# A change to a kernel

A Trainium2 kernel in raw Bass. Each change is traced through the code before it is run; then its result is given, and at the end why.

## The inputs

From the reference program:

~~~python
D_MODEL = 1024
BATCH = 1
SEQ = 256
DEPTH = 2
GRID_W = 64
CTX_LEN = 256
EPS = 1e-6
HEAD_DIM = 64
ATT_HEADS = D_MODEL // 128
ATT_KV_HEADS = ATT_HEADS // 4
ATT_GROUP = ATT_HEADS // ATT_KV_HEADS
WINDOW = 128
BLOCK = 128
ROPE_THETA = 10000.0
ATT_W = ATT_HEADS * HEAD_DIM
KV_W = ATT_KV_HEADS * HEAD_DIM
GLA_HEADS = D_MODEL // 256
GLA_DK = 64
GLA_DV = 64
GLA_LOWRANK = 16
GLA_TAU = 16.0
GLA_CHUNK = 64
GLA_KW = GLA_HEADS * GLA_DK
GLA_VW = GLA_HEADS * GLA_DV
CONV_CH = D_MODEL // 4
CONV_K = 3
MIX_W = ATT_W + GLA_VW + CONV_CH
IN_SIZES = (ATT_W, KV_W, KV_W, GLA_KW, GLA_KW, GLA_VW, GLA_VW, GLA_VW, GLA_LOWRANK, GLA_LOWRANK, CONV_CH, CONV_CH, CONV_CH)
IN_W = ATT_W + 2 * KV_W + 2 * GLA_KW + 3 * GLA_VW + 2 * GLA_LOWRANK + 3 * CONV_CH
D_FF = ((8 * D_MODEL // 3 + 127) // 128) * 128
N_EXPERTS = 8
TOP_K = 2
D_FF_EXPERT = D_FF // 2
N_DENSE = (DEPTH + 1) // 2
N_MOE = DEPTH // 2
kernel_name = 'hybrid_parallel_heads_dit_block'
F32 = jnp.float32
def setup_inputs(seed: int = 0) -> dict:
    key = jax.random.key(seed)
    ks = jax.random.split(key, 24)
    D = D_MODEL
    nrm = lambda k, shape, s: jax.random.normal(k, shape, F32) * s
    return {
        'x': nrm(ks[0], (BATCH, SEQ, D), 1.0),
        'c': nrm(ks[1], (BATCH, D), 1.0),
        'ctx': nrm(ks[2], (BATCH, CTX_LEN, D), 1.0),
        'c_ctx': nrm(ks[3], (D,), 1.0),
        'w_mod': nrm(ks[4], (DEPTH, D, 6 * D), 0.5 * D ** -0.5),
        'b_mod': nrm(ks[5], (DEPTH, 6 * D), 0.02),
        'norm1_g': 1.0 + nrm(ks[6], (DEPTH, D), 0.05),
        'norm2_g': 1.0 + nrm(ks[7], (DEPTH, D), 0.05),
        'w_in': nrm(ks[8], (DEPTH, D, IN_W), D ** -0.5),
        'w_out': nrm(ks[9], (DEPTH, MIX_W, D), MIX_W ** -0.5),
        'attn_sink': nrm(ks[10], (DEPTH, ATT_HEADS), 0.5),
        'gla_w2_f': nrm(ks[11], (DEPTH, GLA_LOWRANK, GLA_KW), GLA_LOWRANK ** -0.5),
        'gla_b_f': nrm(ks[12], (DEPTH, GLA_KW), 0.5),
        'gla_w2_b': nrm(ks[13], (DEPTH, GLA_LOWRANK, GLA_KW), GLA_LOWRANK ** -0.5),
        'gla_b_b': nrm(ks[14], (DEPTH, GLA_KW), 0.5),
        'gla_norm_g': 1.0 + nrm(ks[15], (DEPTH, GLA_DV), 0.05),
        'conv_w': nrm(ks[16], (DEPTH, CONV_K, CONV_CH), CONV_K ** -0.5),
        'ffn_w_gu': nrm(ks[17], (N_DENSE, D, 2 * D_FF), D ** -0.5),
        'ffn_w_down': nrm(ks[18], (N_DENSE, D_FF, D), D_FF ** -0.5),
        'router_w': nrm(ks[19], (N_MOE, D, N_EXPERTS), D ** -0.5),
        'expert_w_gu': nrm(ks[20], (N_MOE, N_EXPERTS, D, 2 * D_FF_EXPERT), D ** -0.5),
        'expert_w_down': nrm(ks[21], (N_MOE, N_EXPERTS, D_FF_EXPERT, D), D_FF_EXPERT ** -0.5),
        'final_norm_g': 1.0 + nrm(ks[22], (D,), 0.05),
    }
def setup_inputs(seed=0):
    import zlib
    import numpy as np
    out = dict(_drawn_inputs(seed))
    spreads = {}
    factors = {'attn_sink': 27.296, 'gla_norm_g': 3.801}
    for name, (base, spread) in spreads.items():
        noise = np.random.default_rng([zlib.crc32(name.encode()), seed]).standard_normal(out[name].shape)
        drawn = base * np.exp(spread * noise) if base else spread * noise
        out[name] = __import__('jax').numpy.asarray(drawn.astype(out[name].dtype))
    for name, factor in factors.items():
        out[name] = (out[name] * factor).astype(out[name].dtype)
    return out
~~~

## The kernel

This version passes the check below. Parts that the changes do not touch are left out, as marked.

~~~python
from contextlib import ExitStack
import numpy as np
import concourse.bass as bass
from concourse import mybir
F32 = mybir.dt.float32
F32R = mybir.dt.float32r
I32 = mybir.dt.int32
U32 = mybir.dt.uint32
ALU = mybir.AluOpType
ACT = mybir.ActivationFunctionType
AX = mybir.AxisListType
P = 128
D = 1024
KT = D // P
CTX, LAT = 256, 256
T = CTX + LAT
NTT = T // P
EPS = 1e-6
LAYERS = 2
HEADS, HD = 8, 64
AT = HEADS * HD // P
CH = 64
NCH = T // CH
GT = 2
TAU = 16.0
FM = 16
FJ = 11
NE = 8
# ... lines 29 to 32 left out
H = 3
PROJ, OUT, BLOCK = FM + 8, KT, 2 * FJ + KT
M0 = 16
SQ0 = 4
LA, LK, LQ, AK, SB, SC, SX, AQ = 0, 1, 3, 5, 6, 8, 10, 12
def build(nc, d, out):
    ctx = ExitStack()
    with ctx:
# ... lines 41 to 53 left out
        reset = sb("reset", [P, T])
# ... lines 55 to 64 left out
        w2 = sb("w2", [CH, LAYERS, GT * P])
        gla_b = sb("gla_b", [P, LAYERS, 2, GT])
# ... lines 67 to 82 left out
        decay = sb("decay", [P, 2, GT * NCH])
        gss = sb("gss", [P, NTT * 8])
# ... lines 85 to 89 left out
        pick = sb("pick", [P, 2, 2, NE])
        region = ExitStack()
        hhi = sb("hhi", [P, KT, T], F32R, region)
# ... lines 93 to 99 stand in the diff
        gb, gkp, gk = sq, xn, hf
        region = ExitStack()
        fhi = sb("fhi", [P, FJ, T], F32R, region)
# ... lines 103 to 119 left out
        before = sb("before", [P, P], F32, region)
# ... lines 121 to 129 left out
        la = sb("la", [CH, T], F32, region)
        lk = sb("lk", [P, GT, T], F32, region)
        lq = sb("lq", [P, GT, T], F32, region)
# ... lines 133 to 137 left out
        vt = sb("vt", [P, NTT, 384], F32, region)
        gate = sb("gate", [P, NTT, 512], F32, region)
        part = ExitStack()
        state = sb("state", [P, 2, NCH + 1, GT * CH], F32, part)
        am = sb("am", [P, 2, 4 * P], F32, part)
        go = sb("go", [P, NTT, 512], F32, part)
        part.close()
        asc = sb("asc", [P, 3072], F32, region)
        akz = sb("akz", [P, 2, T], F32, region)
        region.close()
# ... lines 148 to 153 stand in the diff
        rt2 = asc[:, 1024:2048]
        ps = ctx.enter_context(nc.psum_tensor("ps", [P, 8, 512], F32))
        def sem(name):
            return ctx.enter_context(nc.semaphore(name))
        def sems(name, n):
            return [sem(f"{name}{i}") for i in range(n)]
        landed = sems("landed", R)
        hi_ready = sem("hi_ready")
        lo_ready = sem("lo_ready")
        split_used = sem("split_used")
        mod_done = sem("mod_done")
        modrow_out = sem("modrow_out")
        modT_done = sem("modT_done")
        mod_out = sem("mod_out")
        c_done = sem("c_done")
        c_hi = sem("c_hi")
        const_in = sem("const_in")
        x_in = sem("x_in")
        c_in = sem("c_in")
        init_done = sem("init_done")
        gain_ready = sem("gain_ready")
        sq_ready = sem("sq_ready")
        sumsq_done = sem("sumsq_done")
        rs_ready = sem("rs_ready")
        hf_ready = sem("hf_ready")
        hhi_done = sem("hhi_done")
        hlo_done = sem("hlo_done")
# ... lines 181 to 189 stand in the diff
        abs_done = sems("abs_done", LAYERS)
        sp_ready = sems("sp_ready", LAYERS)
        d_ready = sems("d_ready", LAYERS)
        e_ready = sems("e_ready", LAYERS)
        e_used = sems("e_used", LAYERS)
        kt_done = sems("kt_done", LAYERS)
        kt_out = sems("kt_out", LAYERS)
        dec_ready = sems("dec_ready", LAYERS)
# ... lines 198 to 202 left out
        o_out = sems("o_out", LAYERS)
# ... lines 204 to 214 left out
        pT_out = sems("pT_out", LAYERS)
        pv_done = sems("pv_done", LAYERS)
        esk_ready = sems("esk_ready", LAYERS)
# ... lines 218 to 229 stand in the diff
        flo_ready = sems("flo_ready", LAYERS)
        down_done = sems("down_done", LAYERS)
        down_out = sems("down_out", LAYERS)
        lg_done = sem("lg_done")
        topd_ready = sem("topd_ready")
        tope_ready = sem("tope_ready")
        lgT_done = sem("lgT_done")
        lgT_out = sem("lgT_out")
# ... lines 238 to 261 left out
        def proj_units(l):
            fm = [("fm", l, m) for m in range(FM)]
            return (fm[:5] + [("tv", l, i) for i in range(4)] + fm[5:10] + [("tg", l, i) for i in range(4)]
                    + fm[10:])
        START = mods(0, 0, M0)
# ... lines 267 to 275 left out
        PROJ_STAGE = [proj0, proj_units(1)]
# ... lines 277 to 279 left out
        V_PROJ = [len(START), len(stream0) + 2 * BLOCK]
# ... lines 281 to 361 left out
        def split_hi(act, v, cols, i=None):
            slot = v % R
            if i is None:
                act.wait_ge(landed[slot], 16 * (v // R + 1))
                if v >= H:
                    act.wait_ge(split_used, v - H + 1)
            else:
                act.wait_ge(landed[slot], i * (16 * BLOCK // R) + 16 * (v // R + 1))
                act.wait_ge(split_used, i * BLOCK + (v - H + 1))
            nc.scalar.activation(whi[:, v % H, 0:cols], raw[:, slot, 0:cols], ACT.Copy).then_inc(hi_ready, 1)
        def split_lo(dve, v, cols, i=None):
            dve.wait_ge(hi_ready, v + 1 if i is None else i * BLOCK + (v + 1))
            nc.vector.tensor_tensor(wlo[:, v % H, 0:cols], raw[:, v % R, 0:cols],
                                    whi[:, v % H, 0:cols].bitcast(F32), ALU.subtract).then_inc(lo_ready, 1)
        def x_ready(eng, n, k):
            if n == 0:
                if k == 0:
                    eng.wait_ge(x_in, 16)
            elif n in (1, 3):
                eng.wait_ge(x_mixed[n // 2], k + 1)
            elif n == 2:
                eng.wait_ge(down_out[0], 1 + KT + k + 1)
            else:
                eng.wait_ge(x_last, k + 1)
# ... lines 386 to 391 stand in the diff
            return CTX if l else 0
        def att_tiles(l):
# ... lines 394 to 398 left out
        def gla_reads(l):
            return range(2 if l else 0, NTT)
        @block.tensor
        def _(pe):
            def mod_unit(v):
# ... lines 404 to 413 left out
                for kk in range(2):
                    k = 2 * (q % 4) + kk
                    for w in (whi, wlo):
                        mm = nc.tensor.matmul(ps[0:4, 7, :], c_split[:, k, :], w[:, v % H, kk * 512:(kk + 1) * 512],
                                              start=(k == 0 and w is whi), stop=(k == KT - 1 and w is wlo))
                mm.then_inc(split_used, 1)
            turned = [0]
            def mod_turns(n):
                for g in range(turned[0], n):
# ... lines 423 to 427 left out
                    for m in range(4):
                        mm = nc.tensor.transpose(ps[:, MOD_BANK(g), 4 * m:4 * m + 4],
                                                 modrow[0:4, g % 2, m * P:(m + 1) * P], ident[0:4, 0:4])
                    mm.then_inc(modT_done, 1)
# ... lines 432 to 436 left out
            def fm_tile(v, outp, xh, xl, nk, norm=None):
                s = v % H
                for k in range(nk):
                    if norm is not None:
                        pe.wait_ge(hlo_done, KT * norm + k + 1)
                    mm = three(outp, whi[:, s, k * P:(k + 1) * P], wlo[:, s, k * P:(k + 1) * P],
# ... lines 443 to 448 left out
            def projection(l):
                def fm(v, f):
                    c0 = q_col(l) if f not in (LA, LK, LK + 1, AK) else 0
                    pe.wait_ge(lo_ready, v + 1)
                    if SX <= f - 2 < AQ:
                        pe.wait_ge(cx_out[l], f - 2 - SX + 1)
                    elif f >= 2:
                        pe.wait_ge(fm_out[l], f - 1 - (AQ - SX if f - 2 >= AQ else 0))
                    fm_tile(v, ps[:, f % 2, c0:T], lambda k: hhi[:, k, c0:T], lambda k: hlo[:, k, c0:T],
                            KT, norm=2 * l if f == LA else None).then_inc(split_used, 1)
                def tm(v, i, n, t0):
                    pe.wait_ge(lo_ready, v + 1)
                    s = v % H
                    for kk in range(2):
                        k = 2 * i + kk
                        for t in range(t0, NTT):
# ... lines 465 to 469 left out
                            mm = nc.tensor.matmul(o, hl, wh, start=False, stop=(k == KT - 1))
                    mm.then_inc(split_used, 1)
                for n, (kind, _l, m) in enumerate(PROJ_STAGE[l]):
# ... lines 473 to 478 stand in the diff
                        if m == 0:
                            pe.wait_ge(v_out[l], NTT)
# ... lines 481 to 483 left out
            def gla(l):
                reads = list(gla_reads(l))
                n_u = n_at = n_o = 0
# ... lines 487 to 509 stand in the diff
                    if dr == 0:
                        pe.wait_ge(zeroed[l], 1)
# ... lines 512 to 517 stand in the diff
                            for h in range(4):
                                p, hh = h // 2, h % 2
                                mm = nc.tensor.matmul(
                                    ps[CH * hh:CH * hh + CH, (6, 4)[n_u % 2], (2 * c + p) * CH:(2 * c + p + 1) * CH],
                                    gkt[:, t, c, h * CH:(h + 1) * CH], vt[:, t, P + h * CH:P + (h + 1) * CH],
                                    start=True, stop=True)
                        mm.then_inc(u_done[l], 1)
# ... lines 525 to 530 stand in the diff
                            mm = nc.tensor.matmul(ps[:, n_at % 2, 2 * p * P:2 * (p + 1) * P],
                                                  gkp[:, p, t * P:(t + 1) * P], gqp[:, :, p, t * P:(t + 1) * P],
                                                  start=True, stop=True)
                        mm.then_inc(at_done[l], 1)
                        n_at += 1
                        if l == 0:
# ... lines 537 to 542 stand in the diff
                        bank = 2 + n_o % 2
                        for h in range(4):
                            pv0 = P + h // 2 * P
# ... lines 546 to 548 left out
                        for ci, c in enumerate(gla_chunks(dr)):
                            for h in range(4):
                                p, hh = h // 2, h % 2
                                o0 = h * P + hh * CH
                                mm = nc.tensor.matmul(
# ... lines 554 to 557 left out
                        mm.then_inc(o_done[l], 1)
# ... lines 559 to 562 left out
                pe.wait_ge(st_ready[l], 4 * NTT)
                for f in range(GT):
                    for n, t in enumerate(reads):
                        mm = nc.tensor.transpose(ps[:, 4 + f, t * P:(t + 1) * P],
                                                 gb[:, n // 2, (n % 2) * 256 + f * P:(n % 2) * 256 + (f + 1) * P],
                                                 ident[:, :])
                    mm.then_inc(yT_done[l], 1)
            def attention(l):
                tiles = att_tiles(l)
                for j in range(AT + 1):
                    src = aq[:, j, CTX:T] if j < AT else ak[:, CTX:T]
                    mm = nc.tensor.matmul(ps[:, j // 2, (j % 2) * LAT:(j % 2) * LAT + LAT], rot[:, :], src,
                                          start=True, stop=True)
                mm.then_inc(rot_done[l], 1)
# ... lines 577 to 579 left out
                pe.wait_ge(mixlo[l], GT)
# ... lines 581 to 780 left out
        def _(act):
            done = [0]
            def then(ins):
                done[0] += 1
                ins.then_inc(act_order, 1)
                act.wait_ge(act_order, done[0])
            act.dma_start(c_raw[:, :], d["c"]).then_inc(c_in, 16)
            act.dma_start(xT[:, :, :], d["x"]).then_inc(x_in, 16)
            for name, dst in CONSTS(locals_=dict(
# ... lines 790 to 792 left out
                act.dma_start(dst[:], d[name]).then_inc(const_in, 16)
            def hi(v):
                split_hi(act, v, cols_of(v))
            def mod_rows(v):
                _kind, l, q = unit_of(v)
                if q % 4 == 3:
                    g = l * MODT // 4 + q // 4
                    act.wait_ge(split_used, v + 1)
# ... lines 801 to 809 left out
            def norm_scale(n):
# ... lines 811 to 813 left out
                nc.scalar.activation(rs[:, c0:T], rs[:, c0:T], ACT.Exp, scale=-0.5).then_inc(rs_ready, 1)
# ... lines 815 to 819 left out
            def projection(l):
                c0 = q_col(l)
                for n, (kind, _l, f) in enumerate(PROJ_STAGE[l]):
                    v = V_PROJ[l] + n
                    if kind == "fm" and not SX <= f < AQ:
                        act.wait_ge(split_used, v + 1)
                        src = ps[:, f % 2, :]
                        if f == LA:
                            dst, src = la[:, :], src[0:CH, :]
                        elif f < LQ:
                            dst = lk[:, f - LK, :]
                        elif f < AK:
                            dst, src = lq[:, f - LQ, c0:T], src[:, c0:T]
                        elif f == AK:
                            dst = ak[:, :]
                        elif f < SC:
                            dst, src = s_b[:, f - SB, c0:T], src[:, c0:T]
                        elif f < SX:
                            dst, src = s_c[:, f - SC, c0:T], src[:, c0:T]
                        else:
                            dst, src = aq[:, f - AQ, c0:T], src[:, c0:T]
                        nc.scalar.activation(dst, src, ACT.Copy).then_inc(fm_out[l], 1)
                    if kind == "tg" and f == 3:
                        act.wait_ge(split_used, v + 1)
                        for t in gla_reads(l):
                            nc.scalar.activation(gate[:, t, :], ps[:, 2 + t, :], ACT.Silu).then_inc(g_out[l], 1)
# ... lines 846 to 881 stand in the diff
                            act.wait_ge(u_done[l], NTT)
# ... lines 883 to 891 stand in the diff
                                v = V_GLA0 + 2 * (NTT * dr + step) + n
                                mod_rows(v)
                                hi(v + H)
                        if t in reads:
                            act.wait_ge(o_done[l], n_o + 1)
                            nc.scalar.activation(
                                go[:, t, 256 * dr:256 * dr + 256].rearrange("p (g b n) -> p g b n", b=2, n=CH),
# ... lines 899 to 904 stand in the diff
                nc.scalar.activation(gss[:, 0:n8], gss[:, 0:n8], ACT.Exp, scale=-0.5).then_inc(grs_ready[l], 1)
                c0 = q_col(l)
                act.wait_ge(yT_done[l], GT)
                for f in range(GT):
                    nc.scalar.activation(hhi[:, AT + f, c0:T], ps[:, 4 + f, c0:T], ACT.Copy,
                                         scale=gla_g[:, l:l + 1]).then_inc(mixhi[l], 1)
                act.wait_ge(conv_out[l], 2)
                for f in range(2):
                    nc.scalar.activation(hhi[:, AT + GT + f, c0:T], s_b[:, f, c0:T], ACT.Copy
                                         ).then_inc(mixhi[l], 1)
            def attention(l):
# ... lines 916 to 925 left out
                for i in range(n_items + 4):
                    if i >= 11 and i % 8 == 3:
                        tail((i - 11) // 8)
                    if i < n_items:
# ... lines 930 to 932 left out
                        nc.scalar.activation(prob[:, i % 3, 0:keys(i) * P], ps[:, i % 2, 0:keys(i) * P], ACT.Exp,
                                             bias=negm[:, i:i + 1], scale=HD ** -0.5,
                                             accum_out=psumrow[:, i:i + 1]).then_inc(p_ready[l], 1)
                        h = i % HEADS
                        nc.scalar.activation(esink[:, i:i + 1], sink[:, l, h:h + 1], ACT.Exp,
                                             bias=negm[:, i:i + 1]).then_inc(esk_ready[l], 1)
# ... lines 939 to 1038 left out
            for dst, name in ((slots, "slots"), (before, "before")):
                act.dma_start(dst[:], d[name]).then_inc(moe_const, 16)
# ... lines 1041 to 1048 left out
            nc.scalar.activation(gate2[:, :, 1:2], gate2[:, :, 0:1], ACT.Exp).then_inc(tope_ready, 1)
# ... lines 1050 to 1054 left out
        def _(pool):
            def norm_lo(n):
                c0 = first_col(n)
                for k in range(KT):
                    pool.wait_ge(hhi_done, KT * n + k + 1)
                    nc.gpsimd.tensor_tensor(hlo[:, k, c0:T], hf[:, k % 2, c0:T], hhi[:, k, c0:T].bitcast(F32),
                                            ALU.subtract).then_inc(hlo_done, 1)
            def ffn(l, blocks):
                c0 = q_col(l)
                with pool.Fori(0, blocks) as i:
                    for j in range(FJ):
                        pool.wait_ge(fhi_ready[l], i * FJ + (j + 1))
# ... lines 1067 to 1073 stand in the diff
                        ins = nc.gpsimd.memset(buf, 0.0)
                ins.then_inc(zeroed[l], 1)
                pool.wait_ge(y_ready[l], 1)
                for n in range(2):
                    ins = nc.gpsimd.memset(akz[CH * (1 - n):CH * (2 - n), n, :], 0.0)
                ins.then_inc(zeroed[l], 1)
# ... lines 1080 to 1087 left out
        def _(dve):
            V = nc.vector
            done = [0]
            def then(ins):
                done[0] += 1
                ins.then_inc(dve_order, 1)
                dve.wait_ge(dve_order, done[0])
# ... lines 1095 to 1097 left out
            def mods_in(n):
                for g in range(taken[0], n):
# ... lines 1100 to 1104 left out
                    V.tensor_tensor(mod[:, l, 8 * m:8 * m + 8], modsum[:, g % 2, :], b_mod[:, l, 8 * m:8 * m + 8],
                                    ALU.add).then_inc(mod_out, 1)
# ... lines 1107 to 1117 left out
            def norm_apply(n):
# ... lines 1119 to 1121 left out
                for k in range(KT):
# ... lines 1123 to 1125 left out
                    for kind, a, b in kinds_of(c0):
                        sh = 2 * (3 * KT * which + k) + kind
                        ins = V.tensor_scalar(hf[:, k % 2, a:b], xn[:, k % 2, a:b],
                                              gain[:, l, which, 2 * k + kind:2 * k + kind + 1],
                                              mod[:, l, sh:sh + 1], ALU.mult, ALU.add)
                        if kind == 1:
                            ins.then_inc(hf_ready, 1)
            def projection(l):
                c0 = q_col(l)
                for n, (kind, _l, f) in enumerate(PROJ_STAGE[l]):
                    v = V_PROJ[l] + n
                    if kind == "tv" and f == 3:
                        dve.wait_ge(split_used, v + 1)
                        for t in range(NTT):
                            V.tensor_copy(vt[:, t, :], ps[:, 2 + t, 0:384]).then_inc(v_out[l], 1)
                    if kind == "fm" and SX <= f < AQ:
                        g = f - SX
                        dve.wait_ge(split_used, v + 1)
# ... lines 1144 to 1147 left out
                        V.tensor_tensor(cx[:, g, s0:2, 1:LAT + 1],
                                        ps[:, f % 2, c0:T].rearrange("p (s n) -> p s n", n=LAT),
                                        s_c[:, g, c0:T].rearrange("p (s n) -> p s n", n=LAT),
                                        ALU.mult).then_inc(cx_out[l], 1)
# ... lines 1152 to 1159 stand in the diff
                dve.wait_ge(cx_out[l], g + 1)
                y = s_c[:, g, c0:T].rearrange("p (s n) -> p s n", n=LAT)
                then(V.tensor_scalar(y, cx[:, g, s0:2, 1:LAT + 1], conv_w[:, l, 1, g:g + 1], None, ALU.mult))
                then(V.scalar_tensor_tensor(y, cx[:, g, s0:2, 0:LAT], conv_w[:, l, 0, g:g + 1], y,
                                            ALU.mult, ALU.add))
                then(V.scalar_tensor_tensor(y, cx[:, g, s0:2, 2:LAT + 2], conv_w[:, l, 2, g:g + 1], y,
                                            ALU.mult, ALU.add))
                V.tensor_tensor(s_b[:, g, c0:T], s_c[:, g, c0:T], s_b[:, g, c0:T], ALU.mult
                                ).then_inc(conv_out[l], 1)
            def gla(l):
# ... lines 1170 to 1221 stand in the diff
                        if t in reads:
                            dve.wait_ge(at_done[l], n_at + 1)
                            if n_at:
                                dve.wait_ge(o_done[l], n_at)
                            V.copy_predicated(am[:, dr, :].rearrange("p (h n) -> p h n", n=P),
                                              gmask[:, dr:dr + 1, :].broadcast_to([P, 4, P]),
                                              ps[:, n_at % 2, :].rearrange("p (h n) -> p h n", n=P)
                                              ).then_inc(am_ready[l], 1)
                            n_at += 1
                        dve.wait_ge(u_done[l], n_u + 1)
                        for ci, c in enumerate(gla_chunks(dr)):
                            for p in range(GT):
                                col = p * NCH + 2 * t + c
                                ins = V.scalar_tensor_tensor(
                                    state[:, dr, 2 * step + ci + 1, p * CH:(p + 1) * CH],
                                    state[:, dr, 2 * step + ci, p * CH:(p + 1) * CH],
                                    decay[:, dr, col:col + 1],
                                    ps[:, (6, 4)[n_u % 2], (2 * c + p) * CH:(2 * c + p + 1) * CH],
                                    ALU.mult, ALU.add)
                            ins.then_inc(st_ready[l], 1)
                            dve.wait_ge(st_ready[l], 2 * n_u + ci + 1)
                        if l == 0:
                            for n in range(2):
# ... lines 1245 to 1250 stand in the diff
                sqv = gtt[:, :, :, :].rearrange("p a g t -> p (a g t)")[:, 0:512 * n]
                dve.wait_ge(o_out[l], 2 * n)
                then(V.tensor_tensor(sqv.rearrange("p (t n) -> p t n", t=n), o4, o4, ALU.mult))
                V.tensor_reduce(gss[:, 0:8 * n], sqv.rearrange("p (h n) -> p h n", n=CH), AX.X, ALU.add
                                ).then_inc(ss_ready[l], 1)
                then(V.tensor_tensor(o4, o4, gate[:, t0:NTT, :], ALU.mult))
                dve.wait_ge(grs_ready[l], 1)
                oh = o4.rearrange("p t (h n) -> p (t h) n", n=CH)
# ... lines 1259 to 1261 left out
                V.tensor_tensor(yv, o4[:, :, 0:256], o4[:, :, 256:512], ALU.add).then_inc(y_ready[l], 1)
# ... lines 1263 to 1267 left out
                for f in range(2):
                    dve.wait_ge(mixhi[l], GT + f + 1)
                    V.tensor_tensor(hlo[:, AT + GT + f, c0:T], s_b[:, f, c0:T],
                                    hhi[:, AT + GT + f, c0:T].bitcast(F32), ALU.subtract).then_inc(mixlo[l], 1)
            def attention(l):
# ... lines 1273 to 1275 left out
                dve.wait_ge(yT_done[l], GT)
# ... lines 1277 to 1287 left out
                for kv in range(2):
                    rows = slice(kv * HD, (kv + 1) * HD)
                    V.tensor_tensor(akz[rows, kv, CTX:T], rt1[rows, 0:LAT], rt2[rows, 0:LAT], ALU.add)
                    ins = V.tensor_copy(akz[rows, kv, 0:CTX], ak[rows, 0:CTX])
                ins.then_inc(akz_ready[l], 1)
# ... lines 1293 to 1530 left out
    reset = np.broadcast_to((np.arange(T) % CH != 0).astype(f32), (P, T))
# ... lines 1532 to 1552 left out
    fm, tv, tg, wo, w2 = [], [], [], [], []
# ... lines 1554 to 1556 left out
        la = np.concatenate([w[:, 2048:2064], z, w[:, 2064:2080], z, np.zeros((D, 64), w.dtype)], 1)
# ... lines 1558 to 1560 left out
        for dst, c in ((tv, np.r_[640:768, 1280:1536]), (tg, np.r_[1536:2048])):
# ... lines 1562 to 1601 left out
~~~

## The check

Each version is built for the chip and then run in the instruction-level simulator with its race detector on. The run must end, and the outputs must be finite and agree with the reference within bounds. A version can fail by a data race, a semaphore race, a deadlock, NaN or inf, wrong values, a read of memory that it has not written, or a refusal by the build. The simulator fills memory that was never written with NaN and refuses most reads of bytes that still belong to an earlier tile.

## Change 1, to the kernel above

~~~diff
--- before.py
+++ after.py
@@ -93,7 +93,6 @@
         hlo = sb("hlo", [P, KT, T], F32R, region)
         region.close()
         gtt = sb("gtt", [P, 2, GT, T])
-        gt1, gt2 = gtt[:, 0, :, :], gtt[:, 1, :, :]
         gqp = sb("gqp", [P, 2, GT, T])
         gqb = sb("gqb", [P, 2, GT, T])
         gkt = sb("gkt", [P, NTT, 2, GT * P])
@@ -148,6 +147,9 @@
         region = ExitStack()
         outT = sb("outT", [P, KT, LAT], F32, region)
         region.close()
+        gtf = go[:, :, :].rearrange("p (a g) t -> p a g t", a=2)
+        gt1 = [gtf[:, 0, :, :], gtt[:, 0, :, :]]
+        gt2 = [gtf[:, 1, :, :], gtt[:, 1, :, :]]
         prob = asc[:, 0:1536].rearrange("p (s n) -> p s n", s=3)
         probT = asc[:, 1536:2560].rearrange("p (s n) -> p s n", s=2)
         rt1 = asc[:, 0:1024]
@@ -181,9 +183,7 @@
         fm_done = sems("fm_done", LAYERS)
         fm_out = sems("fm_out", LAYERS)
         cx_out = sems("cx_out", LAYERS)
-        v_done = sems("v_done", LAYERS)
         v_out = sems("v_out", LAYERS)
-        g_done = sems("g_done", LAYERS)
         g_out = sems("g_out", LAYERS)
         conv_out = sems("conv_out", LAYERS)
         z_done = sems("z_done", LAYERS)
@@ -218,12 +218,11 @@
         pn_ready = sems("pn_ready", LAYERS)
         akz_ready = sems("akz_ready", LAYERS)
         zeroed = sems("zeroed", LAYERS)
+        z_out = sems("z_out", LAYERS)
         ahi_ready = sems("ahi_ready", LAYERS)
         alo_ready = sems("alo_ready", LAYERS)
         proj_done = sems("proj_done", LAYERS)
         x_mixed = sems("x_mixed", LAYERS)
-        gate_done = sems("gate_done", LAYERS)
-        up_done = sems("up_done", LAYERS)
         sg_ready = sems("sg_ready", LAYERS)
         fh_ready = sems("fh_ready", LAYERS)
         fhi_ready = sems("fhi_ready", LAYERS)
@@ -386,6 +385,8 @@
         def MOD_BANK(g):
             g_gla = MODT // 4 - 1
             return 5 if g < M0 // 4 else 6 if g < g_gla else 5 if g < g_gla + GLA_MODS // 4 else 2
+        def projected(eng, l):
+            eng.wait_ge(split_used, V_PROJ[l] + len(PROJ_STAGE[l]))
         def first_col(n):
             return CTX if n >= 3 else 0
         def q_col(l):
@@ -473,6 +474,14 @@
                     v = V_PROJ[l] + n
                     if kind == "fm":
                         fm(v, m)
+                        if m == AQ:
+                            pe.wait_ge(g_out[l], len(list(gla_reads(l))))
+                            for dr in range(2):
+                                for p in range(GT):
+                                    nc.tensor.matmul(ps[:, 2 + 2 * dr + p, :],
+                                                     w2[32 * dr:32 * dr + 32, l, p * P:(p + 1) * P],
+                                                     la[32 * dr:32 * dr + 32, :], start=True, stop=True
+                                                     ).then_inc(z_done[l], 1)
                     elif kind == "tv":
                         tm(v, m, 384, 0)
                     elif kind == "tg":
@@ -487,23 +496,14 @@
                 for dr in range(2):
                     if dr == 0:
                         pe.wait_ge(fm_out[l], 14)
-                        pe.wait_ge(cx_out[l], 2)
-                        pe.wait_ge(v_out[l], NTT)
-                        pe.wait_ge(g_out[l], len(reads))
-                    else:
-                        pe.wait_ge(o_out[l], len(reads))
-                    for p in range(GT):
-                        nc.tensor.matmul(ps[:, 2 * dr + p, :], w2[32 * dr:32 * dr + 32, l, p * P:(p + 1) * P],
-                                         la[32 * dr:32 * dr + 32, :], start=True, stop=True
-                                         ).then_inc(z_done[l], 1)
                     if dr and l == 0:
                         pe.wait_ge(mod_out, MODT // 4 + GLA_MODS // 8 - 1)
-                    pe.wait_ge(e_used[l], 4 * dr + 4)
+                    pe.wait_ge(e_used[l], 4 * dr + 1)
                     if dr:
                         pe.wait_ge(st_ready[l], 2 * NTT)
                     for p in range(GT):
                         for t in range(NTT):
-                            mm = nc.tensor.transpose(ps[:, 4 + p, t * P:(t + 1) * P], gk[:, p, t * P:(t + 1) * P],
+                            mm = nc.tensor.transpose(ps[:, 4 * dr + p, t * P:(t + 1) * P], gk[:, p, t * P:(t + 1) * P],
                                                      ident[:, :])
                         mm.then_inc(kt_done[l], 1)
                     pe.wait_ge(kt_out[l], GT * (dr + 1))
@@ -512,6 +512,8 @@
                         if l == 0:
                             pe.wait_ge(mod_out, MODT // 4 - 1)
                     for step, t in enumerate(gla_tiles(dr)):
+                        if n_u == 1:
+                            pe.wait_ge(z_out[l], 1)
                         if n_u >= 2:
                             pe.wait_ge(st_ready[l], 2 * (n_u - 1))
                         for c in range(2):
@@ -525,6 +527,7 @@
                         n_u += 1
                         if t not in reads:
                             continue
+                        pe.wait_ge(e_used[l], 4 * dr + 3)
                         if n_at >= 2:
                             pe.wait_ge(am_ready[l], n_at - 1)
                         for p in range(GT):
@@ -537,6 +540,7 @@
                             for n in range(2):
                                 mod_unit(V_GLA0 + 2 * (n_u - 1) + n)
                         pe.wait_ge(am_ready[l], n_at)
+                        pe.wait_ge(e_used[l], 4 * dr + 4)
                         pe.wait_ge(st_ready[l], 8 * dr + 2 * step + 1)
                         if n_o >= 2:
                             pe.wait_ge(o_out[l], n_o - 1)
@@ -846,36 +850,46 @@
                     if kind == "mod":
                         mod_rows(v)
                     hi(v + H)
+                    if kind == "fm" and f == AQ + 1:
+                        logits_abs(l, 0)
+                        softplus(l, 0)
+                    if kind == "fm" and f == AQ + 2:
+                        key_exp(l, 0)
+                    if kind == "fm" and f == AQ + 3:
+                        ref_exps(l, 0)
+            def logits_abs(l, dr):
+                for p in range(GT):
+                    act.wait_ge(z_done[l], 2 * dr + p + 1)
+                    nc.scalar.activation(gt1[dr][:, p, :], ps[:, 2 + 2 * dr + p, :], ACT.Abs,
+                                         bias=gla_b[:, l, dr, p:p + 1]).then_inc(abs_done[l], 1)
+            def softplus(l, dr):
+                act.wait_ge(abs_done[l], GT * (dr + 1))
+                then(nc.scalar.activation(gt1[dr], gt1[dr], ACT.Exp, scale=-1.0))
+                nc.scalar.activation(gt1[dr], gt1[dr], ACT.Ln, bias=1.0).then_inc(sp_ready[l], 1)
+            def key_exp(l, dr):
+                act.wait_ge(d_ready[l], 2 * dr + 1)
+                if dr:
+                    act.wait_ge(kt_done[l], GT)
+                nc.scalar.activation(gk[:, :, :], gt2[dr], ACT.Exp, scale=1.0 / TAU).then_inc(e_ready[l], 1)
+                last = 0 if dr else CH - 1
+                nc.scalar.activation(decay[:, dr, :],
+                                     gb[:, :, :].rearrange("p g (c n) -> p (g c) n", n=CH)[:, :, last],
+                                     ACT.Exp, scale=1.0 / TAU).then_inc(dec_ready[l], 1)
+            def ref_exps(l, dr):
+                act.wait_ge(d_ready[l], 2 * dr + 2)
+                nc.scalar.activation(gt1[dr], gt2[dr], ACT.Exp, scale=1.0 / TAU).then_inc(e_ready[l], 1)
+                act.wait_ge(e_ready[l], 4 * dr + 2)
+                nc.scalar.activation(gt2[dr], gt2[dr], ACT.Exp, scale=-1.0 / TAU).then_inc(e_ready[l], 1)
+            def query_exp(l, dr):
+                act.wait_ge(e_used[l], 4 * dr + 3)
+                nc.scalar.activation(gt1[dr], gb[:, :, :], ACT.Exp, scale=1.0 / TAU).then_inc(e_ready[l], 1)
             def gla(l):
                 reads = list(gla_reads(l))
                 n_o = 0
                 for dr in range(2):
-                    if dr:
-                        act.wait_ge(e_used[l], 4)
-                        act.wait_ge(kt_done[l], GT)
-                    for p in range(GT):
-                        act.wait_ge(z_done[l], 2 * dr + p + 1)
-                        nc.scalar.activation(gt1[:, p, :], ps[:, 2 * dr + p, :], ACT.Abs,
-                                             bias=gla_b[:, l, dr, p:p + 1]).then_inc(abs_done[l], 1)
-                    act.wait_ge(abs_done[l], GT * (dr + 1))
-                    then(nc.scalar.activation(gt1[:, :, :], gt1[:, :, :], ACT.Exp, scale=-1.0))
-                    nc.scalar.activation(gt1[:, :, :], gt1[:, :, :], ACT.Ln, bias=1.0).then_inc(sp_ready[l], 1)
-                    act.wait_ge(d_ready[l], 2 * dr + 1)
-                    nc.scalar.activation(gt1[:, :, :], gt2[:, :, :], ACT.Exp, scale=1.0 / TAU
-                                         ).then_inc(e_ready[l], 1)
-                    nc.scalar.activation(gk[:, :, :], gt2[:, :, :], ACT.Exp, scale=-1.0 / TAU
-                                         ).then_inc(e_ready[l], 1)
-                    act.wait_ge(e_used[l], 4 * dr + 1)
-                    nc.scalar.activation(gt1[:, :, :], gb[:, :, :], ACT.Exp, scale=1.0 / TAU
-                                         ).then_inc(e_ready[l], 1)
-                    last = 0 if dr else CH - 1
-                    nc.scalar.activation(decay[:, dr, :],
-                                         gb[:, :, :].rearrange("p g (c n) -> p (g c) n", n=CH)[:, :, last],
-                                         ACT.Exp, scale=1.0 / TAU).then_inc(dec_ready[l], 1)
-                    act.wait_ge(d_ready[l], 2 * dr + 2)
-                    act.wait_ge(e_used[l], 4 * dr + 2)
-                    nc.scalar.activation(gk[:, :, :], gt2[:, :, :], ACT.Exp, scale=1.0 / TAU
-                                         ).then_inc(e_ready[l], 1)
+                    if dr == 0:
+                        projected(act, l)
+                        logits_abs(l, 1)
                     for p in range(GT):
                         act.wait_ge(kt_done[l], 2 * dr + p + 1)
                         if dr and p == 0:
@@ -883,9 +897,12 @@
                         for c in range(2):
                             rows = slice(c * CH, (c + 1) * CH)
                             ins = nc.scalar.activation(gkt[rows, :, c, p * P:(p + 1) * P],
-                                                       ps[rows, 4 + p, :].rearrange("p (t n) -> p t n", t=NTT),
+                                                       ps[rows, 4 * dr + p, :].rearrange("p (t n) -> p t n", t=NTT),
                                                        ACT.Copy)
                         ins.then_inc(kt_out[l], 1)
+                    query_exp(l, dr)
+                    if dr == 0:
+                        softplus(l, 1)
                     for step, t in enumerate(gla_tiles(dr)):
                         if l == 0:
                             for n in range(2):
@@ -899,6 +916,10 @@
                                 ps[:, 2 + n_o % 2, :].rearrange("p (g b n) -> p g b n", g=2, n=CH)[:, :, ::3, :],
                                 ACT.Copy).then_inc(o_out[l], 1)
                             n_o += 1
+                        if dr == 0 and step == 1:
+                            key_exp(l, 1)
+                        if dr == 0 and step == 2:
+                            ref_exps(l, 1)
                 act.wait_ge(ss_ready[l], 1)
                 n8 = 8 * len(reads)
                 then(nc.scalar.activation(gss[:, 0:n8], gss[:, 0:n8], ACT.Ln, bias=epsc[:, 0:1], scale=1.0 / CH))
@@ -1067,7 +1088,7 @@
                         nc.gpsimd.tensor_tensor(flo[:, j, c0:T], hf[:, j % 2, c0:T], fhi[:, j, c0:T].bitcast(F32),
                                                 ALU.subtract).then_inc(flo_ready[l], 1)
             def zeros(l):
-                pool.wait_ge(z_done[l], 1)
+                projected(pool, l)
                 for n in range(2):
                     rows = slice(CH * (1 - n), CH * (2 - n))
                     for buf in (gqp[rows, n, :, :], gqb[rows, n, :, :], gkt[rows, :, n, :]):
@@ -1152,8 +1173,59 @@
                     lo(v + H)
                     if kind == "mod":
                         mod_step(v)
-                    if kind == "fm" and AQ < f <= AQ + 2:
-                        conv(l, f - AQ - 1)
+                    if kind == "fm" and AQ <= f < AQ + 2:
+                        conv(l, f - AQ)
+                    if kind == "fm" and f == AQ + 1:
+                        logits_min(l, 0)
+                        log_decay(l, 0)
+                    if kind == "fm" and f == AQ + 2:
+                        decayed_keys(l, 0)
+                    if kind == "fm" and f == AQ + 3:
+                        ref_keys(l, 0)
+            def chunks(x):
+                return x.rearrange("p g (c n) -> p (g c) n", n=CH)
+            def logits_min(l, dr):
+                for p in range(GT):
+                    dve.wait_ge(abs_done[l], 2 * dr + p + 1)
+                    ins = V.tensor_scalar(gt2[dr][:, p, :], ps[:, 2 + 2 * dr + p, :], gla_b[:, l, dr, p:p + 1], 0.0,
+                                          ALU.add, ALU.min)
+                    if p == GT - 1 and dr:
+                        ins.then_inc(z_out[l], 1)
+                        dve.wait_ge(z_out[l], 1)
+                    else:
+                        then(ins)
+            def log_decay(l, dr):
+                dve.wait_ge(sp_ready[l], dr + 1)
+                then(V.tensor_tensor(gt2[dr], gt2[dr], gt1[dr], ALU.subtract))
+                if dr:
+                    dve.wait_ge(dec_ready[l], 1)
+                for p in range(GT):
+                    if dr == 0:
+                        o, m, x = gb[:, p, :], reset[:, :], gt2[dr][:, p, :]
+                    else:
+                        o, m, x = gb[:, p, ::-1], reset[:, :], gt2[dr][:, p, ::-1]
+                    then(V.tensor_tensor_scan(o, m, x, 0.0, ALU.mult, ALU.add))
+                last = 0 if dr else CH - 1
+                gbc = chunks(gb[:, :, :])
+                V.tensor_tensor(chunks(gt2[dr]), gbc[:, :, last:last + 1].broadcast_to([P, GT * NCH, CH]), gbc,
+                                ALU.subtract).then_inc(d_ready[l], 1)
+            def decayed_keys(l, dr):
+                dve.wait_ge(e_ready[l], 4 * dr + 1)
+                V.tensor_tensor(gk[:, :, :], gk[:, :, :], lk[:, :, :], ALU.mult).then_inc(e_used[l], 1)
+                ref = CH // 2 if dr == 0 else CH - 1 - CH // 2
+                gbc = chunks(gb[:, :, :])
+                V.tensor_tensor(chunks(gt2[dr]), gbc, gbc[:, :, ref:ref + 1].broadcast_to([P, GT * NCH, CH]),
+                                ALU.subtract).then_inc(d_ready[l], 1)
+            def ref_keys(l, dr):
+                dve.wait_ge(e_ready[l], 4 * dr + 3)
+                V.tensor_tensor(gkp[:, :, :], gt2[dr], lk[:, :, :], ALU.mult).then_inc(e_used[l], 1)
+            def queries(l, dr, dst):
+                c0 = q_col(l)
+                for n in range(2):
+                    rows = slice(CH * n, CH * (n + 1))
+                    ins = V.scalar_tensor_tensor(dst[rows, n, :, c0:T], gt1[dr][rows, :, c0:T], HD ** -0.5,
+                                                 lq[rows, :, c0:T], ALU.mult, ALU.mult)
+                ins.then_inc(e_used[l], 1)
             def conv(l, g):
                 c0 = q_col(l)
                 s0 = c0 // CTX
@@ -1170,52 +1242,19 @@
                 reads = list(gla_reads(l))
                 c0 = q_col(l)
                 n_at = 0
-                def chunks(x):
-                    return x[:, :, :].rearrange("p g (c n) -> p (g c) n", n=CH)
                 then(V.memset(am[:, :, :], 0.0))
                 then(V.memset(state[:, :, 0, :], 0.0))
                 for dr in range(2):
-                    for p in range(GT):
-                        dve.wait_ge(abs_done[l], 2 * dr + p + 1)
-                        if dr and p == 0:
-                            dve.wait_ge(e_ready[l], 4)
-                        then(V.tensor_scalar(gt2[:, p, :], ps[:, 2 * dr + p, :], gla_b[:, l, dr, p:p + 1], 0.0,
-                                             ALU.add, ALU.min))
-                    dve.wait_ge(sp_ready[l], dr + 1)
-                    then(V.tensor_tensor(gt2[:, :, :], gt2[:, :, :], gt1[:, :, :], ALU.subtract))
-                    if dr:
-                        dve.wait_ge(dec_ready[l], 1)
-                    for p in range(GT):
-                        if dr == 0:
-                            o, m, x = gb[:, p, :], reset[:, :], gt2[:, p, :]
-                        else:
-                            o, m, x = gb[:, p, ::-1], reset[:, :], gt2[:, p, ::-1]
-                        then(V.tensor_tensor_scan(o, m, x, 0.0, ALU.mult, ALU.add))
-                    ref = CH // 2 if dr == 0 else CH - 1 - CH // 2
-                    last = 0 if dr else CH - 1
-                    V.tensor_tensor(chunks(gt2), chunks(gb),
-                                    chunks(gb)[:, :, ref:ref + 1].broadcast_to([P, GT * NCH, CH]), ALU.subtract
-                                    ).then_inc(d_ready[l], 1)
-                    dve.wait_ge(e_ready[l], 4 * dr + 1)
-                    if dr:
+                    if dr == 0:
+                        projected(dve, l)
+                    else:
+                        ref_keys(l, dr)
                         dve.wait_ge(o_done[l], len(reads))
-                    for n in range(2):
-                        rows = slice(CH * n, CH * (n + 1))
-                        ins = V.scalar_tensor_tensor(gqp[rows, n, :, c0:T], gt1[rows, :, c0:T], HD ** -0.5,
-                                                     lq[rows, :, c0:T], ALU.mult, ALU.mult)
-                    ins.then_inc(e_used[l], 1)
-                    dve.wait_ge(e_ready[l], 4 * dr + 2)
-                    V.tensor_tensor(gkp[:, :, :], gk[:, :, :], lk[:, :, :], ALU.mult).then_inc(e_used[l], 1)
-                    V.tensor_tensor(chunks(gt2), chunks(gb)[:, :, last:last + 1].broadcast_to([P, GT * NCH, CH]),
-                                    chunks(gb), ALU.subtract).then_inc(d_ready[l], 1)
-                    dve.wait_ge(e_ready[l], 4 * dr + 3)
-                    for n in range(2):
-                        rows = slice(CH * n, CH * (n + 1))
-                        ins = V.scalar_tensor_tensor(gqb[rows, n, :, c0:T], gt1[rows, :, c0:T], HD ** -0.5,
-                                                     lq[rows, :, c0:T], ALU.mult, ALU.mult)
-                    ins.then_inc(e_used[l], 1)
+                    queries(l, dr, gqp)
+                    if dr == 0:
+                        logits_min(l, 1)
                     dve.wait_ge(e_ready[l], 4 * dr + 4)
-                    V.tensor_tensor(gk[:, :, :], gk[:, :, :], lk[:, :, :], ALU.mult).then_inc(e_used[l], 1)
+                    queries(l, dr, gqb)
                     dve.wait_ge(dec_ready[l], dr + 1)
                     for step, t in enumerate(gla_tiles(dr)):
                         n_u = NTT * dr + step
@@ -1245,6 +1284,10 @@
                                 v = V_GLA0 + 2 * n_u + n
                                 lo(v + H)
                                 mod_step(v)
+                        if dr == 0 and step == 0:
+                            log_decay(l, 1)
+                        if dr == 0 and step == 2:
+                            decayed_keys(l, 1)
                 n = len(reads)
                 t0 = reads[0]
                 o4 = go[:, t0:NTT, :]
~~~

### Trace

1. Hunks in order.
   - `gt1`/`gt2` become lists. Index 0 is a view of `go`; index 1 is a view of `gtt`.
   - Unused semaphores are dropped and `z_out` is added.
   - `projected` waits on `split_used` for the whole projection.
   - PE: all four z matmuls move behind `fm` AQ, into banks 2 to 5. Key transposes go to banks `4 * dr + p`. Waits on `z_out` and `e_used` are added; waits on `cx_out`, `v_out`, `g_out` and `o_out` go.
   - ACT and DVE: gla preparation is split into helpers. Direction 0, `query_exp` and `queries` apart, runs inside the projection; direction 1 runs inside direction 0's steps.
   - Pool: `zeros` waits on `projected`. `conv` moves one tile earlier.

2. Views. `go` is [P,4,512], and "p (a g) t" with a=2 gives two [P,2,512] blocks, the shape of `gtt[:, 0]`. `hhi` and `hlo` are 4096 elements each, 8192 in all. `gtt`, `gqp`, `gqb` and `gkt` are 2048 each, and they take those released bytes. Do direction 0's early writes hit live `hhi`? They go to `decay`, `go`, `sq`, `hf` and `xn`, none of which lies there. The norm's users of the last three finish before PE passes `pe.wait_ge(hlo_done, ...)` at f = LA.

3. Later writes over `hhi`/`hlo`. ACT writes `gt1[1]` after `projected(act, l)`. DVE writes `gqp` and `gt2[1]` after `projected(dve, l)`, and Pool memsets after `projected(pool, l)`. Each covers the last projection matmul's `split_used` increment. Closed.

4. Is `go` overwritten while it still holds gt1[0]? The last reader is `queries(l, 0, gqb)`, the fourth `e_used`. The output matmuls wait `pe.wait_ge(e_used[l], 4 * dr + 4)`, and ACT copies into `go` only after `o_done`. `akz` shares the first 768 elements of `go`. Its memset waits `y_ready`, and layer 1's tile AQ+1 comes after layer 0's attention through the x chain.

5. Counts, direction 0.
   - `e_used`: keys 1, reference keys 2, `gqp` 3, `gqb` 4. Direction 1 gives 5 to 8.
   - `e_ready`: key_exp 1, ref_exps 2 and 3, query_exp 4; then 5 to 8.
   - `d_ready`: 1, 2, then 3, 4.
   - The waits 4dr+1, 4dr+3 and 4dr+4 match. `queries(l,0,gqp)` has no wait of its own, but `ref_keys` already took `e_ready` 3 on DVE, past gt1's 2. For dr=1 `ref_keys` precedes it likewise.

6. Same-engine hazards. ScalarE writes gt2 in place only after `act.wait_ge(e_ready[l], 4 * dr + 2)`. In `log_decay` the subtract and scans go through `then`, and the last direction-1 minimum has its own `dve.wait_ge(z_out[l], 1)`. The `d_ready` subtract is followed by `decayed_keys`, which waits `e_ready`, itself behind `d_ready`. `gb` is overwritten for direction 1 after `dec_ready` 1 and `e_ready` 4, so both ACT readers are finished.

7. `gk` and `gkp`. `key_exp(l, 1)` waits `kt_done` 2, so the first transposes have read `gk`. `ref_keys(l, 1)` overwrites `gkp` after DVE has waited every direction-0 `at_done`. `gqp` and `gqb` are rewritten after `o_done` len(reads).

8. The arithmetic. Before: gkp = exp(-(gb-ref)/TAU)·lk, and gk from last-gb. Now `gt2` holds the negative exponential, and `gk` is exp((last-gb)/TAU)·lk. Same values, different order.

9. Removed waits. `v_out` NTT is taken at the first "tg" unit. `g_out` is taken before the z matmuls. `cx_out` 2 was waited by `fm` at f=13. `fm_out` 14 remains and frees banks 0 and 1. `la` was copied before f=2 could run, so the z input exists.

10. Moved `conv`: g=0 at f=12 and g=1 at f=13. The cx tiles are f=10 and 11, so `cx_out` g+1 is already issued. Its three steps still use `then`.

11. Banks. z direction 0 is in 2 and 3, read before `d_ready` 1, long before outputs use 2 and 3. Key transposes dr=0 use 0 and 1, and scores reuse them after `kt_out` 2. The u matmuls use 6, then 4; the second waits `pe.wait_ge(z_out[l], 1)`, after both direction-1 readers. dr=1 keys use 4 and 5 after `st_ready` 8 and, in layer 0, the `mod_out` wait. Within `logits_abs`/`logits_min`, DVE waits `abs_done` per bank, so ACT and DVE do not share one.

12. Bank 5 in layer 0. `MOD_BANK` gives 5 for group MODT//4 - 1 and on. z direction 1, p=1, stays in bank 5 until `z_out`. Step 0's `mod_unit` calls stand before the `z_out` wait at `n_u == 1`, and `e_used` 3 precedes `logits_min(l, 1)`. Could a turn in step 0 overwrite z? `mod_unit` itself writes bank 7. The lines that call `mod_turns` and its waits are left out, so whether the turn falls in step 0 or step 1 is not visible. From step 1 on, `z_out` covers it.

13. Deadlock search.
   - Projection: ACT at AQ+1 needs `z_done`, issued after `fm` AQ. DVE's `log_decay` needs `sp_ready` from that same ACT tile. ACT's key_exp at AQ+2 needs `d_ready` 1. ref_exps at AQ+3 needs `d_ready` 2, from DVE at AQ+2. Weight splits run H=3 ahead, and nothing returns.
   - Steps: DVE step 0 `log_decay(1)` needs softplus, issued by ACT before its steps. ACT step 1 key_exp needs `d_ready` 3. DVE step 2 needs `e_ready` 5, and ACT step 2 needs `d_ready` 4.
   - Direction 1: PE needs `e_used` 5, already issued; `ref_keys` needs `e_ready` 7, issued at ACT step 2. query_exp needs `e_used` 7, which needs neither the new `kt_out` nor PE's dr=1 work.
   
   It terminates.

14. Zeros. Pool clears rows CH*(1-n) of half n; `queries` and the gkt copies write the other rows. PE waits `zeroed` 1 before using them. Layer 1 fills columns 256 to 511 and reads only those.

15. Weighing. No printed line yields a certain fault. The riskiest printed new access is `go` as scratch, closed by the `e_used` 4dr+4 wait. The remaining doubt is a modulation transpose into bank 5 during step 0, a possible race resting on lines left out. The forecast is a pass.

Verdict before the run: it passes the check (chance of passing: 64 in 100).

### Result

The version failed with a data race.

~~~text
PsumBankConflict: PSUM bank conflict (core 0): DVE READ(ps) and the earlier PE WRITE(ps) both use PSUM bank 5, partitions 0-31, and nothing orders them: the earlier instruction is PE instruction #850 and engine DVE is only synchronized with PE instructions through #824.
Prior Instruction I-2048 :  PE Matmult out=[dt.float32@ps_set+2572:[[4096, 128], [1, 4]]] in=[dt.float32@ident_set:[[128, 4], [1, 4]], dt.float32@modrow_set+896:[[1024, 4], [1, 128]]] start_tensor_calc=True stop_tensor_calc=True is_transpose=True tile_size=(32, 128) tile_position=(0, 0)  update:S[modT_done]++1
Current Instruction I-8352 : DVE TensorScalarPtr wait:S[abs_done0]>=4 out=[dt.float32@gtt_set+1536:[[2048, 128], [1, 512]]] in=[dt.float32@ps_set+2560:[[4096, 128], [1, 512]], dt.float32@gla_b_set+3:[[8, 128], [1, 1]], 0] op0=AluOpType.add reverse0=False op1=AluOpType.min reverse1=False apply_transpose=False is_tensor_scalar_addr=False is_scalar_tensor_tensor=False is_tensor_tensor_scan=False negate_second_output=False  update:S[z_out0]++1
~~~

## Trying a fix

Step 12 found it. PE #850 is a `modrow` transpose at `ps` element 2572, bank 5; DVE's bank 5 read increments `z_out0`, yet PE first waits `z_out` at `n_u == 1`. Step 0's `mod_unit` calls need that wait, placed directly before them so its u and score matmuls keep their place.

~~~diff
--- before.py
+++ after.py
@@ -538,4 +538,5 @@
                         n_at += 1
                         if l == 0:
+                            pe.wait_ge(z_out[l], 1)
                             for n in range(2):
                                 mod_unit(V_GLA0 + 2 * (n_u - 1) + n)
~~~

The bank 5 transpose now follows both readers, since `logits_min` waits `abs_done` 4 before it increments `z_out`. No cycle appears: `logits_abs(l, 1)` and `logits_min(l, 1)` need only the projection, the direction-0 exponentials and the early z matmuls. Layer 1 keeps its wait at `n_u == 1`. The remaining risk is a second fault hidden behind this one, in the moved direction-1 work or in left-out lines; a pass is likelier. Chance of passing: 85 in 100.

The patched version passed the check.

The run confirms that the bank 5 conflict is gone and that no second fault was behind it; the patched version was not run on a chip. The patch cures: the first `mod_unit` of layer 0's steps now follows the last read of z. That step 0's calls issue the turn rests on left-out lines; the message and the pass bear it out. It gives up the overlap of step 0's modulation matmuls, which write bank 7, with those reads. In layer 0's later steps the added wait orders nothing more.

## Why change 1 failed

The message and the Trainium skill's PSUM page give the rule: two engines may not touch one bank and quadrant unordered. A chip is exposed too: that page measures an error and wrong reads on overlap, and a transpose landing first replaces 16 columns of z. Before the change, direction 1's z used banks 2 and 3, and of this preparation only the keys used bank 5, released by `kt_out` ahead of the steps.

The trace in hindsight. Step 12 reached the place, asked the right question, and left it open; step 15 then counted it as a pass. The forecast of a pass held only if no turn fell before the wait on `z_out`, and nothing printed showed that.

Printed lines pointed the other way. Direction 0 waits `pe.wait_ge(mod_out, MODT // 4 - 1)` before its steps. That covers groups 0 to MODT//4 - 2, so group `g_gla = MODT // 4 - 1`, the first late one in bank 5, may still be pending. No printed PE wait before the first `mod_unit` calls follows DVE's direction-1 z reads (`kt_out` follows only ScalarE's, in `logits_abs(l, 1)`).

Step 12 also misstates `MOD_BANK`: bank 5 also serves g below `M0 // 4`, and late groups only below `g_gla + GLA_MODS // 4`, after which it gives bank 2. Step 1 places all of direction 1's preparation inside direction 0's steps, but `logits_abs(l, 1)`, `softplus(l, 1)` and `logits_min(l, 1)` stand before them, and `ref_keys(l, 1)`, the `queries` and `query_exp(l, 1)` after them.

To carry over. When a change moves a result to another PSUM bank, or keeps it longer in one, list every other writer of that bank, helpers such as `MOD_BANK` included, and check that the wait for the last read stands before the first such write issued after the result, not one loop step later.
